# A change to a kernel

A Trainium2 kernel in Tile. Each change is traced through the code before it is run; then its result is given, and at the end why.

## The inputs

From the reference program:

~~~python
D_MODEL = 1024
BATCH = 1
SEQ = 256
DEPTH = 2
DEC_BATCH = 1
DEC_SEQ = 256
PAST_LEN = 128
GRID_W = 64
HEAD_DIM = 64
A_HEADS = D_MODEL // 256
A_V_DIM = 2 * HEAD_DIM
A_WIDTH = A_HEADS * A_V_DIM
B_HEADS = D_MODEL // 128
B_WIDTH = B_HEADS * HEAD_DIM
AB_IN = 3 * A_WIDTH + 3 * B_WIDTH
C_HEADS = D_MODEL // HEAD_DIM
C_KV_HEADS = C_HEADS // 4
C_GROUP = C_HEADS // C_KV_HEADS
C_IN = (C_HEADS + 2 * C_KV_HEADS) * HEAD_DIM
ROPE_AXIS_DIM = HEAD_DIM // 2
ROPE_THETA = 10000.0
NA_ROWS_MAX = 8
NA_COLS = 16
Q_BLOCK = 128
D_FF = 2816
NORM_EPS = 1e-6
N_EVEN = (DEPTH + 1) // 2
N_ODD = DEPTH // 2
kernel_name = 'hybrid_diff_na_axial_gqa_macaron_encoder'
_drawn_inputs = setup_inputs
def setup_inputs(seed: int = 0) -> dict:
    key = jax.random.key(seed)
    keys = jax.random.split(key, 32)
    def nrm(i, shape, scale):
        return scale * jax.random.normal(keys[i], shape, jnp.float32)
    def gain(i, shape):
        return 1.0 + 0.02 * jax.random.normal(keys[i], shape, jnp.float32)
    return {
        'x_prompt': nrm(0, (BATCH, SEQ, D_MODEL), 1.0),
        'x_sample': nrm(1, (DEC_BATCH, DEC_SEQ, D_MODEL), 1.0),
        'ffn1_norm': gain(2, (DEPTH, D_MODEL)),
        'ffn1_w_gate': nrm(3, (DEPTH, D_MODEL, D_FF), D_MODEL ** -0.5),
        'ffn1_w_up': nrm(4, (DEPTH, D_MODEL, D_FF), D_MODEL ** -0.5),
        'ffn1_w_down': nrm(5, (DEPTH, D_FF, D_MODEL), D_FF ** -0.5),
        'mix_norm': gain(6, (DEPTH, D_MODEL)),
        'ab_w_in': nrm(7, (N_EVEN, D_MODEL, AB_IN), D_MODEL ** -0.5),
        'ab_w_out': nrm(8, (N_EVEN, A_WIDTH + B_WIDTH, D_MODEL), (A_WIDTH + B_WIDTH) ** -0.5),
        'a_q_norm': gain(9, (N_EVEN, HEAD_DIM)),
        'a_k_norm': gain(10, (N_EVEN, HEAD_DIM)),
        'a_lambda_q1': nrm(11, (N_EVEN, HEAD_DIM), 0.1),
        'a_lambda_k1': nrm(12, (N_EVEN, HEAD_DIM), 0.1),
        'a_lambda_q2': nrm(13, (N_EVEN, HEAD_DIM), 0.1),
        'a_lambda_k2': nrm(14, (N_EVEN, HEAD_DIM), 0.1),
        'a_sub_norm': gain(15, (N_EVEN, A_V_DIM)),
        'b_q_norm': gain(16, (N_EVEN, HEAD_DIM)),
        'b_k_norm': gain(17, (N_EVEN, HEAD_DIM)),
        'b_rpb': nrm(18, (N_EVEN, B_HEADS, 2 * NA_ROWS_MAX - 1, 2 * NA_COLS - 1), 0.1),
        'c_w_in': nrm(19, (N_ODD, D_MODEL, C_IN), D_MODEL ** -0.5),
        'c_w_out': nrm(20, (N_ODD, C_HEADS * HEAD_DIM, D_MODEL), (C_HEADS * HEAD_DIM) ** -0.5),
        'c_q_norm': gain(21, (N_ODD, HEAD_DIM)),
        'c_k_norm': gain(22, (N_ODD, HEAD_DIM)),
        'ffn2_norm': gain(23, (DEPTH, D_MODEL)),
        'ffn2_w_gate': nrm(24, (DEPTH, D_MODEL, D_FF), D_MODEL ** -0.5),
        'ffn2_w_up': nrm(25, (DEPTH, D_MODEL, D_FF), D_MODEL ** -0.5),
        'ffn2_w_down': nrm(26, (DEPTH, D_FF, D_MODEL), D_FF ** -0.5),
        'final_norm': gain(27, (DEPTH, D_MODEL)),
    }
def setup_inputs(seed=0):
    import zlib
    import numpy as np
    out = dict(_drawn_inputs(seed))
    spreads = {}
    factors = {'ffn1_norm': 3.925,
     'mix_norm': 2.742,
     'a_q_norm': 4.968,
     'a_k_norm': 4.824,
     'a_lambda_k2': 2.714,
     'a_sub_norm': 5.149,
     'b_q_norm': 8.0,
     'b_k_norm': 8.0,
     'b_rpb': 4.661,
     'c_q_norm': 8.0,
     'c_k_norm': 8.0,
     'ffn2_norm': 5.307}
    for name, (base, spread) in spreads.items():
        noise = np.random.default_rng([zlib.crc32(name.encode()), seed]).standard_normal(out[name].shape)
        drawn = base * np.exp(spread * noise) if base else spread * noise
        out[name] = __import__('jax').numpy.asarray(drawn.astype(out[name].dtype))
    for name, factor in factors.items():
        out[name] = (out[name] * factor).astype(out[name].dtype)
    return out
~~~

## The kernel

This version passes the check below. Parts that the changes do not touch are left out, as marked.

~~~python
import math
from contextlib import ExitStack
import concourse.bass as bass
import concourse.tile as tile
from concourse import mybir
from concourse._compat import with_exitstack
F32 = mybir.dt.float32
F32R = mybir.dt.float32r
AF = mybir.ActivationFunctionType
ALU = mybir.AluOpType
AX = mybir.AxisListType
PSUM = bass.MemoryType.PSUM
P = 128
D = 1024
KC = D // P
T = 512
DFF = 2816
NFC = DFF // P
NH = 2
HF = NFC // NH
EPS = 1e-6
LAMBDA_INIT = 0.8 - 0.6 * math.exp(-0.3 * 0)
STAGES = 6
CST = {}
# ... lines 25 to 29 left out
NCST = _n
NPER = CST["lam"][0]
class WeightStream:
    def __init__(self, nc, raw_pool, pool, pieces):
        self.nc = nc
        self.raw_pool = raw_pool
        self.pool = pool
        self.pieces = pieces
        self.raw = {}
        self.ready = {}
        self.n_dma = 0
        self.n_split = 0
        self.n_use = 0
    def load_to(self, i):
        while self.n_dma <= min(i, len(self.pieces) - 1):
            src = self.pieces[self.n_dma]
            n = src.shape[1]
            t = self.raw_pool.tile([P, 2048], F32, tag="raw", name=f"raw{self.n_dma}")
            self.nc.sync.dma_start(t[:, :n], src)
            self.raw[self.n_dma] = (t, n)
            self.n_dma += 1
    def split_to(self, i):
        while self.n_split <= min(i, len(self.pieces) - 1):
            k = self.n_split
            self.load_to(k)
            t, n = self.raw.pop(k)
            hi = self.pool.tile([P, 2048], F32R, tag="wh", name=f"wh{k}")
            lo = self.pool.tile([P, 2048], F32R, tag="wl", name=f"wl{k}")
            self.nc.scalar.activation(hi[:, :n], t[:, :n], AF.Copy)
            self.nc.vector.tensor_tensor(lo[:, :n], t[:, :n], hi[:, :n].bitcast(F32), ALU.subtract)
            self.ready[k] = (hi, lo)
            self.n_split += 1
    def next(self, ahead=2):
        i = self.n_use
        self.n_use += 1
        self.split_to(i + ahead)
        self.load_to(i + ahead + 2)
        return self.ready.pop(i)
@with_exitstack
def hybrid_trunk_kernel(ctx, tc, x, cst, wgu1, wd1, wgu2, wd2, win_ab, wout_ab, win_c, wout_c, ali, nab, y):
    nc = tc.nc
    V, A, G, PE = nc.vector, nc.scalar, nc.gpsimd, nc.tensor
    per = ctx.enter_context(tc.tile_pool(name="per", bufs=1))
    rawp = ctx.enter_context(tc.tile_pool(name="rawp", bufs=2))
    wp = ctx.enter_context(tc.tile_pool(name="wp", bufs=3))
    sm = ctx.enter_context(tc.tile_pool(name="sm", bufs=4))
    acc_p = ctx.enter_context(tc.tile_pool(name="acc_p", bufs=3, space=PSUM))
    sc_p = ctx.enter_context(tc.tile_pool(name="sc_p", bufs=2, space=PSUM))
    tr_p = ctx.enter_context(tc.tile_pool(name="tr_p", bufs=2, space=PSUM))
    pv_p = ctx.enter_context(tc.tile_pool(name="pv_p", bufs=1, space=PSUM))
    ctx.enter_context(tc.manual_schedule())
    def acc(name):
        return acc_p.tile([P, T], F32, tag="acc", name=name)
    def trp(name):
        return tr_p.tile([P, T], F32, tag="tr", name=name)
    def small(w, name):
        return sm.tile([P, 8], F32, tag=name, name=name)[:, :w]
    pieces = []
    for l in range(2):
        for h in range(NH):
            pieces += [wgu1[l, h * HF + f] for f in range(HF)]
            pieces += [wd1[l, h, d] for d in range(KC)]
        if l == 0:
            pieces += [win_ab[i] for i in range(12)] + [wout_ab[i] for i in range(4)]
        else:
            pieces += [win_c[i] for i in range(6)] + [wout_c[i] for i in range(4)]
        for h in range(NH):
            pieces += [wgu2[l, h * HF + f] for f in range(HF)]
            pieces += [wd2[l, h, d] for d in range(KC)]
    ws = WeightStream(nc, rawp, wp, pieces)
    cs = per.tile([P, NPER], F32, name="cs")
    nc.sync.dma_start(cs, cst[:, :NPER])
    X = per.tile([P, KC, T], F32, name="X")
    for c in range(KC):
        nc.sync.dma_start(X[:, c, :], x[c])
    ws.load_to(1)
    def C(name, a=0, b=None):
        o, w = CST[name]
        return cs[:, o + a:o + (w if b is None else b)]
    ident = C("ident")
    def gain(norm, l, c):
        j = (norm * 2 + l) * KC + c
        return C("gain", j, j + 1)
    ones = per.tile([P, P], F32, name="ones")
    V.memset(ones, 1.0)
    mhalf = per.tile([P, 16], F32, name="mhalf")
    V.memset(mhalf, -0.5)
    def pow_rsqrt(out, var):
        G.tensor_tensor(out, var, mhalf[:, :out.shape[1]], ALU.pow)
    class Norm:
        def __init__(self, gains, finals=None):
            self.gains = gains
            self.finals = finals
        def feed(self, c):
            if c == 0:
                self.hi = per.tile([P, KC, T], F32R, tag="xh", name="xh")
                self.lo = per.tile([P, KC, T], F32R, tag="xl", name="xl")
                self.sums = [per.tile([P, T], F32, tag=f"sum{i}", name=f"sum{i}")
                             for i in range(1 if self.finals is None else 2)]
            g = self.gains[c]
            A.activation(self.hi[:, c], X[:, c], AF.Identity, scale=g)
            V.scalar_tensor_tensor(self.lo[:, c], in0=X[:, c], scalar=g, in1=self.hi[:, c].bitcast(F32),
                                   op0=ALU.mult, op1=ALU.subtract)
            for i, s in enumerate(self.sums):
                sc = 1.0 if i == 0 else self.finals[c]
                if c == 0:
                    A.activation(s, X[:, c], AF.Square, scale=sc)
                else:
                    q = per.tile([P, T], F32, tag="sq", name="sq")
                    A.activation(q, X[:, c], AF.Square, scale=sc)
                    V.tensor_tensor(s, s, q, ALU.add)
        def stats(self):
            ps = pv_p.tile([P, T], F32, tag="pv", name="stat")
            n = len(self.sums)
            for i, s in enumerate(self.sums):
                for j in range(4):
                    PE.matmul(ps[:, 4 * i + j:4 * i + j + 1], lhsT=s[:, j * P:(j + 1) * P], rhs=ones[:, 0:1],
                              start=True, stop=True)
            m = small(4, "m")
            V.tensor_scalar(m, ps[:, 0:4], 1.0 / D, EPS, op0=ALU.mult, op1=ALU.add)
            self.r = per.tile([P, 4], F32, tag="r", name="r")
            pow_rsqrt(self.r, m)
            self.s = self.r
            if n == 2:
# ... lines 154 to 161 left out
                self.s = per.tile([P, 4], F32, tag="s", name="s")
                V.tensor_tensor(self.s, q2, self.r, ALU.mult)
        def spread(self, r, pool, tag):
            dg = per.tile([P, 4, P], F32, tag="sq", name="dg")
            V.tensor_tensor(dg, ident.unsqueeze(1).to_broadcast([P, 4, P]),
                            r.unsqueeze(2).to_broadcast([P, 4, P]), ALU.mult)
            ps = pv_p.tile([P, T], F32, tag="pv", name="bc")
            PE.matmul(ps, lhsT=ones, rhs=dg.rearrange("p a b -> p (a b)"), start=True, stop=True)
            out = pool.tile([P, T], F32, tag=tag, name=tag, bufs=1)
            V.tensor_copy(out, ps)
            return out
    def product(ps, terms, first=True, last=True):
        n = len(terms)
        for i, (wh, wl, xh, xl) in enumerate(terms):
            PE.matmul(ps, lhsT=wh, rhs=xh, start=(first and i == 0), stop=False)
            PE.matmul(ps, lhsT=wh, rhs=xl, start=False, stop=False)
            PE.matmul(ps, lhsT=wl, rhs=xh, start=False, stop=(last and i == n - 1))
    def product_t(ps, terms, first=True, last=True):
        n = len(terms)
        for i, (xh, xl, wh, wl) in enumerate(terms):
            PE.matmul(ps, lhsT=xh, rhs=wh, start=(first and i == 0), stop=False)
            PE.matmul(ps, lhsT=xh, rhs=wl, start=False, stop=False)
            PE.matmul(ps, lhsT=xl, rhs=wh, start=False, stop=(last and i == n - 1))
    def ffn(norm, nxt, boundary=None):
        with tc.tile_pool(name="ffn", bufs=2, reuse_waits="tile") as fp:
            S = None
            for h in range(NH):
                acts = []
                for f in range(HF):
                    wh, wl = ws.next()
                    wh = wh.rearrange("p (g k f) -> p g k f", g=2, k=KC)
                    wl = wl.rearrange("p (g k f) -> p g k f", g=2, k=KC)
                    pss = []
                    for g in range(2):
                        ps = acc("gu")
                        product(ps, [(wh[:, g, k], wl[:, g, k], norm.hi[:, k], norm.lo[:, k]) for k in range(KC)])
                        pss.append(ps)
                        if h == 0 and f == 0 and g == 0:
                            norm.stats()
                    if h == 0 and f == 0:
                        S = norm.spread(norm.s, fp, "S")
                    gs = fp.tile([P, T], F32, tag="gs", name="gs")
                    V.tensor_tensor(gs, pss[0], S, ALU.mult)
                    sg = fp.tile([P, T], F32, tag="sg", name="sg")
                    A.activation(sg, gs, AF.Silu)
                    us = fp.tile([P, T], F32, tag="us", name="us")
                    V.tensor_tensor(us, pss[1], S, ALU.mult)
                    a32 = fp.tile([P, T], F32, tag="a32", name="a32")
                    V.tensor_tensor(a32, sg, us, ALU.mult)
                    ah = fp.tile([P, T], F32R, tag="ah", name="ah", bufs=HF + 3)
                    al = fp.tile([P, T], F32R, tag="al", name="al", bufs=HF + 3)
                    A.activation(ah, a32, AF.Copy)
                    V.tensor_tensor(al, a32, ah.bitcast(F32), ALU.subtract)
                    acts.append((ah, al))
                    if boundary is not None and h == 0:
                        if f == 1:
                            R = norm.spread(norm.r, fp, "R")
# ... lines 219 to 222 left out
                for d in range(KC):
                    wh, wl = ws.next()
                    wh = wh[:, :HF * P].rearrange("p (f d) -> p f d", f=HF)
                    wl = wl[:, :HF * P].rearrange("p (f d) -> p f d", f=HF)
# ... lines 227 to 231 left out
    class Interleave:
        def __init__(self, **buffers):
            self.now = 0.0
            self.free = buffers
            self.tasks = []
        def take(self, name):
            self.free[name] -= 1
            assert self.free[name] >= 0, name
        def give(self, name):
            self.free[name] += 1
        def add(self, gen):
            t = [gen, 0.0, None]
            if self.run(t):
                self.tasks.append(t)
        def run(self, t):
            r = next(t[0], None)
            if r is None:
                return False
            t[1], t[2] = self.now + r[0], r[1]
            return True
        def ready(self, t):
            return t[1] <= self.now and self.can(t)
        def can(self, t):
            if callable(t[2]):
                return t[2]()
            return t[2] is None or self.free[t[2]] > 0
        def step(self, force=False):
            for t in self.tasks:
                if self.ready(t):
                    break
            else:
                able = [t for t in self.tasks if self.can(t)]
                if not force or not able:
                    assert not force, "no task can run"
                    return False
                t = min(able, key=lambda t: t[1])
                self.now = max(self.now, t[1])
            if not self.run(t):
                self.tasks.remove(t)
            return True
        def need(self, name):
            while self.free[name] <= 0:
                self.step(True)
        def spent(self, us):
            self.now += us
    def in_proj_group(norm, w, req, stats, il):
        wh, wl = w
        wh = wh.rearrange("p (k n) -> p k n", k=KC)
        wl = wl.rearrange("p (k n) -> p k n", k=KC)
        ps = acc("ip")
        for j in range(2):
            t = 2 * req + j
            cols = slice(t * P, (t + 1) * P)
            for k in range(KC):
                product_t(ps[:, j * 256:(j + 1) * 256], [(norm.hi[:, k, cols], norm.lo[:, k, cols], wh[:, k], wl[:, k])],
                          k == 0, k == KC - 1)
                if k % 4 == 3:
                    il.spent(1.3)
                    if not (j == 1 and k == KC - 1):
                        il.step()
        if stats:
            norm.stats()
        return ps
    def out_proj(merged, nxt, il, korder):
        class Out:
            def __init__(self, d, w):
                self.d = d
                self.w = [a.rearrange("p (d k n) -> p d k n", d=2, k=KC) for a in w]
                self.ps = None
                self.left = list(korder)
            def some(self, n):
                done = 0
                while done < n and self.left and merged.ready(self.left[0]):
                    k = self.left.pop(0)
                    if self.ps is None:
                        self.ps = acc("op")
                    wh, wl = self.w
                    j = self.d % 2
                    product(self.ps, [(wh[:, j, k], wl[:, j, k], merged.hi[:, k], merged.lo[:, k])],
                            k == korder[0], not self.left)
                    il.spent(0.65)
                    done += 1
                if done and not self.left:
                    V.tensor_tensor(X[:, self.d], self.ps, X[:, self.d], ALU.add)
                    nxt.feed(self.d)
                return done
        w0 = ws.next()
        w1 = ws.next(1)
        outs = [Out(0, w0), Out(1, w0), Out(2, w1)]
        while il.tasks:
            if not il.step():
                for o in outs:
                    if o.some(2):
                        break
                else:
                    il.step(True)
        for i, o in enumerate(outs):
            o.some(KC)
            if i == 1:
                ws.split_to(ws.n_use + 1)
        Out(3, w1).some(KC)
        for dp in range(2, 4):
            w = ws.next()
            for j in range(2):
                Out(2 * dp + j, w).some(KC)
    class Merged:
        def __init__(self, pool, il):
            self.il = il
            self.hi = pool.tile([P, KC, T], F32R, name="mh", bufs=1)
            self.lo = pool.tile([P, KC, T], F32R, name="ml", bufs=1)
            self.at = {}
        def ready(self, c):
            t = max(self.at.get((c, r), 1e9) for r in range(2))
            return t < 1e9 and (not self.il.tasks or t + 3.0 <= self.il.now)
        def put(self, c, req, ps, scale=None):
            cols = slice(req * 256, (req + 1) * 256)
            self.at[c, req] = self.il.now
            h, l = self.hi[:, c, cols], self.lo[:, c, cols]
            if scale is None:
                A.activation(h, ps, AF.Copy)
                V.tensor_tensor(l, ps, h.bitcast(F32), ALU.subtract)
            else:
                A.activation(h, ps, AF.Identity, scale=scale)
                V.scalar_tensor_tensor(l, in0=ps, scalar=scale, in1=h.bitcast(F32), op0=ALU.mult, op1=ALU.subtract)
    def scores(il, qT, kT, pool, bias):
        sc = [sc_p.tile([P, T], F32, tag="sc", name="sc") for _ in range(2)]
        for qt in range(2):
            for j in range(2):
                PE.matmul(sc[j][:, qt * 256:(qt + 1) * 256], lhsT=qT[64 * j:64 * j + 64, qt * P:(qt + 1) * P],
                          rhs=kT[64 * j:64 * j + 64, :], start=True, stop=True)
        il.take("e")
        il.spent(1.7)
        e = pool.tile([P, 2, 2, 256], F32, tag="e", name="e")
        nm = small(4, "nm")
        sums = small(4, "sums")
        for j in range(2):
            if bias is None:
                V.tensor_reduce(nm[:, 2 * j:2 * j + 2], sc[j].rearrange("p (a k) -> p a k", a=2), AX.X,
                                ALU.max, negate=True)
            for qt in range(2):
                i = 2 * j + qt
                s = sc[j][:, qt * 256:(qt + 1) * 256]
                if bias is None:
                    A.activation(e[:, j, qt], s, AF.Exp, bias=nm[:, i:i + 1], accum_out=sums[:, i:i + 1])
                else:
                    V.tensor_tensor_reduce(e[:, j, qt], s, bias(j, qt), -1.0, 3.0e38, op0=ALU.add, op1=ALU.min,
                                           accum_out=nm[:, i:i + 1])
                    A.activation(e[:, j, qt], e[:, j, qt], AF.Exp, bias=nm[:, i:i + 1], scale=-1.0,
                                 accum_out=sums[:, i:i + 1])
        rec = small(4, "rec")
        V.reciprocal(rec, sums)
        return e, rec
    def transpose_probs(p, pool):
        tp = trp("pt")
        for kt in range(2):
            for qt in range(2):
                PE.transpose(tp[:, kt * 256 + qt * P:kt * 256 + (qt + 1) * P], p[:, qt, kt * P:(kt + 1) * P], ident)
        return tp
    def pair_unit(il, e, rec, pool, pt_bufs, values, put):
        for j in range(2):
            for qt in range(2):
                i = 2 * j + qt
                V.tensor_scalar(e[:, j, qt], e[:, j, qt], rec[:, i:i + 1], None, op0=ALU.mult)
        yield 7.0, "PT2"
        pts = []
        il.take("PT2")
        for j in range(2):
            tp = transpose_probs(e[:, j], pool)
            pt = pool.tile([P, 2, 256], F32, tag="PT", name="PT", bufs=pt_bufs)
            if j == 0:
                A.activation(pt.rearrange("p a b -> p (a b)"), tp, AF.Copy)
            else:
                V.tensor_copy(pt.rearrange("p a b -> p (a b)"), tp)
            pts.append(pt)
        il.give("e")
        il.spent(0.9)
        yield 3.0, None
        pv = pv_p.tile([P, T], F32, tag="pv", name="pv")
        for kt in range(2):
            for j in range(2):
                PE.matmul(pv[64 * j:64 * j + 64, :256], lhsT=values(kt, j), rhs=pts[j][:, kt], start=(kt == 0),
                          stop=(kt == 1), skip_group_check=True)
        il.give("PT2")
        il.spent(0.9)
        put(pv[:, :256])
    def mixer_ab(norm, nxt):
        with tc.tile_pool(name="ab", bufs=2, reuse_waits="tile") as ap:
            il = Interleave(T=2, qkT=3, e=2, PT=8, PT2=4, o=2)
            merged = Merged(ap, il)
            V_ = {}
            tabs = {}
            lamc = ap.tile([P, 256], F32, name="lamc", bufs=1)
            nc.sync.dma_start(lamc, cst[:, NPER:NPER + 256])
            lamp = ap.tile([P, 2, 64], F32, name="lamp", bufs=1)
            lamv = lamc.rearrange("p (a b d) -> p a b d", a=2, b=2)
            V.tensor_tensor(lamp, lamv[:, :, 0], lamv[:, :, 1], ALU.mult)
            lams = ap.tile([P, 2], F32, name="lams", bufs=1)
            V.tensor_reduce(lams, lamp, AX.X, ALU.add)
            lame = ap.tile([P, 2], F32, name="lame", bufs=1)
            A.activation(lame, lams, AF.Exp)
            coef = ap.tile([P, 4], F32, name="coef", bufs=1)
            V.memset(coef, 1.0)
            nl = ap.tile([P, 1], F32, name="nl", bufs=1)
            V.tensor_tensor(nl, lame[:, 1:2], lame[:, 0:1], ALU.subtract)
            for i in (2, 3):
                V.tensor_scalar(coef[:, i:i + 1], nl, 1.0, -LAMBDA_INIT, op0=ALU.mult, op1=ALU.add)
            asub = ap.tile([P, 1], F32, name="asub", bufs=1)
            V.tensor_scalar(asub, C("asub"), 1.0 - LAMBDA_INIT, None, op0=ALU.mult)
            qk = ap.tile([P, 4], F32, name="qkg", bufs=1)
# ... lines 441 to 443 left out
            def load_tab(key, src):
                t = ap.tile([P, 2, 256], F32, tag="tab", name="tab", bufs=4)
                nc.sync.dma_start(t, src)
                tabs[key] = t
            def v_group(ps, req, half, name):
                if name not in V_:
                    V_[name] = ap.tile([P, 4, 512], F32, tag="V", name=name, bufs=1)
                for j in range(2):
                    t = 2 * req + j
                    A.activation(V_[name][:, t, half * 256:(half + 1) * 256], ps[:, j * 256:(j + 1) * 256],
                                 AF.Identity, scale=norm.r[:, t:t + 1])
            def qk_prepare(ps, req, gq, unit):
                il.take("T")
                tt = ap.tile([P, 512], F32, tag="T", name="T")
                for j in range(2):
# ... lines 459 to 461 left out
                sq = per.tile([P, T], F32, tag="sq", name="tsq")
                A.activation(sq, tt, AF.Square)
                ss = small(8, "ss")
                V.tensor_reduce(ss, sq.rearrange("p (a d) -> p a d", d=64), AX.X, ALU.add)
                ms = small(8, "ms")
                V.tensor_scalar(ms, ss, 1.0 / 64, EPS, op0=ALU.mult, op1=ALU.add)
                rs = small(8, "rs")
                pow_rsqrt(rs, ms)
                V.tensor_tensor(tt.rearrange("p (a d) -> p a d", d=64), tt.rearrange("p (a d) -> p a d", d=64),
                                rs.unsqueeze(2).to_broadcast([P, 8, 64]), ALU.mult)
                yield 7.0, "qkT"
                il.take("qkT")
                tp = trp("qkt")
                for j in range(2):
                    for b in range(2):
                        PE.transpose(tp[:, b * 256 + j * P:b * 256 + (j + 1) * P],
                                     tt[:, j * 256 + b * P:j * 256 + (b + 1) * P], ident)
                qkT = ap.tile([P, 2, 256], F32, tag="qkT", name="qkT", bufs=3)
                for b in range(2):
                    A.activation(qkT[:, b], tp[:, b * 256:(b + 1) * 256], AF.Identity, scale=qk[:, gq + b:gq + b + 1])
                il.give("T")
                il.spent(0.45)
                yield 2.5, "e"
                yield from unit(qkT, req)
            def na_unit(hp):
                def run(qkT, req):
                    e, rec = scores(il, qkT[:, 0], qkT[:, 1], ap, lambda j, qt: tabs["n", 2 * hp + j][:, qt])
                    il.give("qkT")
                    yield from pair_unit(
                        il, e, rec, ap, 8,
                        lambda kt, j: V_["vb"][:, 2 * req + kt, (2 * hp + j) * 64:(2 * hp + j + 1) * 64],
                        lambda ps: merged.put(4 + hp, req, ps))
                return run
            def diff_unit(h):
                def run(qkT, req):
                    e, rec = scores(il, qkT[:, 0], qkT[:, 1], ap, lambda j, qt: tabs["d", h][:, qt])
                    il.give("qkT")
                    cf = small(4, "cf")
                    V.tensor_tensor(cf, rec, coef, ALU.mult)
                    for qt in range(2):
                        V.tensor_scalar(e[:, 1, qt], e[:, 1, qt], cf[:, 2 + qt:3 + qt], None, op0=ALU.mult)
                        V.scalar_tensor_tensor(e[:, 0, qt], in0=e[:, 0, qt], scalar=cf[:, qt:qt + 1],
                                               in1=e[:, 1, qt], op0=ALU.mult, op1=ALU.add)
                    yield 7.0, "PT"
                    il.take("PT")
                    tp = transpose_probs(e[:, 0], ap)
                    pt = ap.tile([P, 2, 256], F32, tag="PT", name="PT", bufs=8)
                    A.activation(pt.rearrange("p a b -> p (a b)"), tp, AF.Copy)
                    il.give("e")
                    il.spent(0.45)
                    yield 3.0, lambda: va_done.get(req, 1e9) + 2.0 <= il.now and il.free["o"] > 0
                    il.take("o")
                    pv = pv_p.tile([P, T], F32, tag="pv", name="pv")
                    for qt in range(2):
                        for kt in range(2):
                            PE.matmul(pv[:, qt * P:(qt + 1) * P], lhsT=pt[:, kt, qt * P:(qt + 1) * P],
                                      rhs=V_["va"][:, 2 * req + kt, h * P:(h + 1) * P],
                                      start=(kt == 0), stop=(kt == 1))
                    il.give("PT")
                    il.spent(1.0)
                    ss = small(2, "oss")
                    o = ap.tile([P, 2, P], F32, tag="o", name="o", bufs=2)
                    for qt in range(2):
                        A.activation(o[:, qt], pv[:, qt * P:(qt + 1) * P], AF.Square, accum_out=ss[:, qt:qt + 1])
                    ms = small(2, "oms")
                    V.tensor_scalar(ms, ss, 1.0 / P, EPS, op0=ALU.mult, op1=ALU.add)
                    rs = small(2, "ors")
                    pow_rsqrt(rs, ms)
                    for qt in range(2):
                        V.tensor_scalar(o[:, qt], pv[:, qt * P:(qt + 1) * P], rs[:, qt:qt + 1], None, op0=ALU.mult)
                    yield 5.0, None
                    tp = trp("ot")
                    for qt in range(2):
                        PE.transpose(tp[:, qt * P:(qt + 1) * P], o[:, qt], ident)
                    il.give("o")
                    il.spent(0.25)
                    merged.put(h, req, tp[:, :256], asub)
                return run
            va_done = {}
            for i in range(12):
                if i == 0:
                    load_tab(("n", 0), nab[0])
                    load_tab(("n", 1), nab[1])
                if 2 <= i < 5:
                    load_tab(("n", 2 * (i - 1)), nab[2 * (i - 1)])
                    load_tab(("n", 2 * (i - 1) + 1), nab[2 * (i - 1) + 1])
                if 5 <= i < 9:
                    load_tab(("d", i - 5), ali[i - 5])
                w = ws.next()
                for req in range(2):
                    ps = in_proj_group(norm, w, req, i == 0 and req == 0, il)
                    if i < 2:
                        v_group(ps, req, i, "vb")
                    elif i < 10:
                        il.need("T")
                        unit, g = (na_unit(i - 2), 2) if i < 6 else (diff_unit(i - 6), 0)
                        il.add(qk_prepare(ps, req, g, unit))
                    else:
                        v_group(ps, req, i - 10, "va")
                        if i == 11:
                            va_done[req] = il.now
                    il.step()
            out_proj(merged, nxt, il, [4, 5, 6, 7, 0, 1, 2, 3])
    def mixer_c(norm, nxt):
        with tc.tile_pool(name="cc", bufs=2, reuse_waits="tile") as ap:
            il = Interleave(T=2, qT=4, e=2, PT2=2)
            merged = Merged(ap, il)
            vt = ap.tile([P, 4, 256], F32, name="cv", bufs=1)
            kT = ap.tile([P, 4, T], F32, name="kT", bufs=1)
            rope = {}
            o0, o1 = CST["cq"][0], NCST
            ropec = ap.tile([P, o1 - o0], F32, name="ropec", bufs=1)
            nc.sync.dma_start(ropec, cst[:, o0:o1])
            def RC(name):
                o, w = CST[name]
                return ropec[:, o - o0:o - o0 + w]
            for nm in ("cq", "ck"):
                rc = ap.tile([P, 2, 64], F32, name=nm + "c", bufs=1)
                rsn = ap.tile([P, 2, 64], F32, name=nm + "s", bufs=1)
# ... lines 581 to 585 left out
            def roped(ps, req, nm):
                tt = ap.tile([P, 512], F32, tag="T", name="T")
# ... lines 588 to 591 left out
                sq = per.tile([P, T], F32, tag="sq", name="tsq")
# ... lines 593 to 600 left out
                a = ap.tile([P, 512], F32, tag="ra", name="ra")
                b = ap.tile([P, 512], F32, tag="rb", name="rb", bufs=1)
# ... lines 603 to 613 left out
            def k_prepare(ps, req):
                il.take("e")
                a, rs = roped(ps, req, "ck")
                kd = ap.tile([P, 2, 4, 2, 64], F32, tag="e", name="kd")
                for j in range(2):
                    for s in range(2):
                        V.tensor_tensor(kd[:, j, :, s], a[:, j * 256:(j + 1) * 256].rearrange("p (h d) -> p h d", d=64),
                                        rs[:, 4 * j:4 * j + 4].unsqueeze(2).to_broadcast([P, 4, 64]), ALU.mult)
                yield 9.0, None
                il.spent(0.9)
                for half in range(2):
                    tp = trp("kt")
                    for g in range(2):
                        for j in range(2):
                            PE.transpose(tp[:, g * 256 + j * P:g * 256 + (j + 1) * P],
                                         kd[:, j, 2 * half + g].rearrange("p s d -> p (s d)"), ident)
                    A.activation(kT[:, 2 * half:2 * half + 2, req * 256:(req + 1) * 256],
                                 tp.rearrange("p (g q) -> p g q", g=2), AF.Copy)
                il.give("e")
            def q_prepare(ps, req, kv):
                il.take("T")
                a, rs = roped(ps, req, "cq")
                av = a.rearrange("p (h d) -> p h d", d=64)
                V.tensor_tensor(av, av, rs.unsqueeze(2).to_broadcast([P, 8, 64]), ALU.mult)
                yield 9.0, "qT"
                il.take("qT")
                il.spent(0.45)
                tp = trp("qt")
                for b in range(2):
                    for j in range(2):
                        PE.transpose(tp[:, b * 256 + j * P:b * 256 + (j + 1) * P],
                                     a[:, j * 256 + b * P:j * 256 + (b + 1) * P], ident)
                qT = ap.tile([P, 2, 256], F32, tag="qT", name="qT", bufs=4)
                A.activation(qT.rearrange("p a b -> p (a b)"), tp, AF.Copy, scale=0.125)
                il.give("T")
                yield 2.5, "e"
                il.add(unit(qT, 0, req, kv))
                yield 1.0, "e"
                yield from unit(qT, 1, req, kv)
            def unit(qT, b, req, kv):
                e, rec = scores(il, qT[:, b], kT[:, kv, req * 256:(req + 1) * 256], ap, None)
                if b == 1:
                    il.give("qT")
                yield from pair_unit(il, e, rec, ap, 4,
                                     lambda kt, j: vt[:, 2 * req + kt, kv * 64:(kv + 1) * 64],
                                     lambda ps: merged.put(2 * kv + b, req, ps))
            for i in range(6):
                w = ws.next()
                for req in range(2):
                    ps = in_proj_group(norm, w, req, i == 0 and req == 0, il)
                    if i == 0:
                        il.need("e")
                        il.add(k_prepare(ps, req))
                    elif i == 1:
# ... lines 668 to 676 left out
    def gains(norm, l):
        return [gain(norm, l, c) for c in range(KC)]
    def finish(norm):
        norm.stats()
        R = norm.spread(norm.r, per, "sum0")
        for c in range(KC):
            V.scalar_tensor_tensor(X[:, c], in0=X[:, c], scalar=gain(3, 1, c), in1=R, op0=ALU.mult, op1=ALU.mult)
            nc.sync.dma_start(y[c], X[:, c])
    comb = per.tile([P, KC], F32, name="comb")
# ... lines 686 to 714 left out
def kernel(**inputs):
    import numpy as np
    import concourse.bacc as bacc
    from concourse.bass_utils import run_bass_kernel_spmd
    f32 = np.float32
    a = {k: np.asarray(v) for k, v in inputs.items()}
    con = np.ascontiguousarray
    x = con(np.concatenate([a["x_prompt"][0], a["x_sample"][0]], 0).T).reshape(KC, P, T)
    def gate_up(g, u):
        w = np.stack([g, u], 1).reshape(2, 2, KC, P, NFC, P)
        return con(w.transpose(0, 4, 3, 1, 2, 5)).reshape(2, NFC, P, 2 * KC * P)
    def down(w):
        w = w.reshape(2, NH, HF, P, KC, P)
        return con(w.transpose(0, 1, 4, 3, 2, 5)).reshape(2, NH, KC, P, HF * P)
    def in_proj(w, cols):
        w = w[:, cols].reshape(KC, P, -1, 256)
        return con(w.transpose(2, 1, 0, 3)).reshape(-1, P, KC * 256)
    def out_proj(w):
        w = w.reshape(KC, P, 4, 2, P)
        return con(w.transpose(2, 1, 3, 0, 4)).reshape(4, P, 2 * KC * P)
# ... lines 735 to 749 left out
    row, col = pos // 64, pos % 64
# ... lines 751 to 759 left out
    cos = np.tile(np.cos(ang).astype(f32).reshape(256, 1, 32), (1, 2, 1)).reshape(256, 64)
    sn = np.sin(ang).astype(f32).reshape(256, 32)
    sin = np.concatenate([-sn, sn], 1)
    def tok(t):
        return con(t.reshape(2, P, 64).transpose(1, 0, 2)).reshape(P, 128)
    def rows(v):
        return np.broadcast_to(v[None, :], (P, v.shape[0]))
# ... lines 767 to 769 left out
    parts = {
# ... lines 771 to 773 left out
        "qk": np.stack([np.tile(a[k][0], 2) for k in ("a_q_norm", "a_k_norm", "b_q_norm", "b_k_norm")], 1),
# ... lines 775 to 788 left out
    args = [nc.dram_tensor(k, v.shape, F32, kind="ExternalInput").ap() for k, v in arrays.items()]
    args.append(nc.dram_tensor("y", (KC, P, T), F32, kind="ExternalOutput").ap())
# ... lines 791 to 796 left out
~~~

## The check

Each version is built for the chip and then run in the instruction-level simulator with its race detector on. The run must end, and the outputs must be finite and agree with the reference within bounds. A version can fail by a data race, a semaphore race, a deadlock, NaN or inf, wrong values, a read of memory that it has not written, or a refusal by the build. The simulator fills memory that was never written with NaN and refuses most reads of bytes that still belong to an earlier tile. Tile gives a tile its slot at its first write; tiles of one tag take their slots in the order in which the code first writes them, while other ready work may be reordered; a deadlock over slots is found when the kernel is built.

## Change 1, to the kernel above

~~~diff
--- before.py
+++ after.py
@@ -40,6 +40,7 @@
         self.n_dma = 0
         self.n_split = 0
         self.n_use = 0
+        self.col = 0
     def load_to(self, i):
         while self.n_dma <= min(i, len(self.pieces) - 1):
             src = self.pieces[self.n_dma]
@@ -48,22 +49,34 @@
             self.nc.sync.dma_start(t[:, :n], src)
             self.raw[self.n_dma] = (t, n)
             self.n_dma += 1
-    def split_to(self, i):
-        while self.n_split <= min(i, len(self.pieces) - 1):
-            k = self.n_split
-            self.load_to(k)
-            t, n = self.raw.pop(k)
+    def split_some(self, i, cols):
+        if self.n_split > min(i, len(self.pieces) - 1):
+            return False
+        k = self.n_split
+        self.load_to(k)
+        t, n = self.raw[k]
+        if self.col == 0:
             hi = self.pool.tile([P, 2048], F32R, tag="wh", name=f"wh{k}")
             lo = self.pool.tile([P, 2048], F32R, tag="wl", name=f"wl{k}")
-            self.nc.scalar.activation(hi[:, :n], t[:, :n], AF.Copy)
-            self.nc.vector.tensor_tensor(lo[:, :n], t[:, :n], hi[:, :n].bitcast(F32), ALU.subtract)
             self.ready[k] = (hi, lo)
+        hi, lo = self.ready[k]
+        c = slice(self.col, min(self.col + cols, n))
+        self.nc.scalar.activation(hi[:, c], t[:, c], AF.Copy)
+        self.nc.vector.tensor_tensor(lo[:, c], t[:, c], hi[:, c].bitcast(F32), ALU.subtract)
+        self.col += cols
+        if self.col >= n:
+            self.col = 0
             self.n_split += 1
+            del self.raw[k]
+        return True
+    def split_to(self, i):
+        while self.split_some(i, 2048):
+            pass
     def next(self, ahead=2):
         i = self.n_use
         self.n_use += 1
         self.split_to(i + ahead)
-        self.load_to(i + ahead + 2)
+        self.load_to(i + 4)
         return self.ready.pop(i)
 @with_exitstack
 def hybrid_trunk_kernel(ctx, tc, x, cst, wgu1, wd1, wgu2, wd2, win_ab, wout_ab, win_c, wout_c, ali, nab, y):
@@ -240,14 +253,14 @@
         def give(self, name):
             self.free[name] += 1
         def add(self, gen):
-            t = [gen, 0.0, None]
+            t = [gen, 0.0, None, True]
             if self.run(t):
                 self.tasks.append(t)
         def run(self, t):
             r = next(t[0], None)
             if r is None:
                 return False
-            t[1], t[2] = self.now + r[0], r[1]
+            t[1], t[2], t[3] = self.now + r[0], r[1], len(r) == 2
             return True
         def ready(self, t):
             return t[1] <= self.now and self.can(t)
@@ -256,6 +269,9 @@
                 return t[2]()
             return t[2] is None or self.free[t[2]] > 0
         def step(self, force=False):
+            for t in [t for t in self.tasks if not t[3]]:
+                if self.ready(t) and not self.run(t):
+                    self.tasks.remove(t)
             for t in self.tasks:
                 if self.ready(t):
                     break
@@ -287,6 +303,7 @@
                           k == 0, k == KC - 1)
                 if k % 4 == 3:
                     il.spent(1.3)
+                    ws.split_some(ws.n_use + 1, 512)
                     if not (j == 1 and k == KC - 1):
                         il.step()
         if stats:
@@ -315,7 +332,7 @@
                     V.tensor_tensor(X[:, self.d], self.ps, X[:, self.d], ALU.add)
                     nxt.feed(self.d)
                 return done
-        w0 = ws.next()
+        w0 = ws.next(1)
         w1 = ws.next(1)
         outs = [Out(0, w0), Out(1, w0), Out(2, w1)]
         while il.tasks:
@@ -378,21 +395,25 @@
                                            accum_out=nm[:, i:i + 1])
                     A.activation(e[:, j, qt], e[:, j, qt], AF.Exp, bias=nm[:, i:i + 1], scale=-1.0,
                                  accum_out=sums[:, i:i + 1])
+        return e, sums
+    def inverse(sums):
         rec = small(4, "rec")
         V.reciprocal(rec, sums)
-        return e, rec
+        return rec
     def transpose_probs(p, pool):
         tp = trp("pt")
         for kt in range(2):
             for qt in range(2):
                 PE.transpose(tp[:, kt * 256 + qt * P:kt * 256 + (qt + 1) * P], p[:, qt, kt * P:(kt + 1) * P], ident)
         return tp
-    def pair_unit(il, e, rec, pool, pt_bufs, values, put):
+    def pair_unit(il, e, sums, pool, pt_bufs, values, put):
+        yield 4.0, None, 0
+        rec = inverse(sums)
         for j in range(2):
             for qt in range(2):
                 i = 2 * j + qt
                 V.tensor_scalar(e[:, j, qt], e[:, j, qt], rec[:, i:i + 1], None, op0=ALU.mult)
-        yield 7.0, "PT2"
+        yield 2.0, "PT2"
         pts = []
         il.take("PT2")
         for j in range(2):
@@ -405,7 +426,7 @@
             pts.append(pt)
         il.give("e")
         il.spent(0.9)
-        yield 3.0, None
+        yield 3.0, "pv"
         pv = pv_p.tile([P, T], F32, tag="pv", name="pv")
         for kt in range(2):
             for j in range(2):
@@ -416,7 +437,7 @@
         put(pv[:, :256])
     def mixer_ab(norm, nxt):
         with tc.tile_pool(name="ab", bufs=2, reuse_waits="tile") as ap:
-            il = Interleave(T=2, qkT=3, e=2, PT=8, PT2=4, o=2)
+            il = Interleave(T=2, qkT=3, e=2, PT=8, PT2=4, o=2, pv=1)
             merged = Merged(ap, il)
             V_ = {}
             tabs = {}
@@ -467,9 +488,10 @@
                 V.tensor_scalar(ms, ss, 1.0 / 64, EPS, op0=ALU.mult, op1=ALU.add)
                 rs = small(8, "rs")
                 pow_rsqrt(rs, ms)
+                yield 5.0, None, 0
                 V.tensor_tensor(tt.rearrange("p (a d) -> p a d", d=64), tt.rearrange("p (a d) -> p a d", d=64),
                                 rs.unsqueeze(2).to_broadcast([P, 8, 64]), ALU.mult)
-                yield 7.0, "qkT"
+                yield 2.0, "qkT"
                 il.take("qkT")
                 tp = trp("qkt")
                 for j in range(2):
@@ -485,32 +507,34 @@
                 yield from unit(qkT, req)
             def na_unit(hp):
                 def run(qkT, req):
-                    e, rec = scores(il, qkT[:, 0], qkT[:, 1], ap, lambda j, qt: tabs["n", 2 * hp + j][:, qt])
+                    e, sums = scores(il, qkT[:, 0], qkT[:, 1], ap, lambda j, qt: tabs["n", 2 * hp + j][:, qt])
                     il.give("qkT")
                     yield from pair_unit(
-                        il, e, rec, ap, 8,
+                        il, e, sums, ap, 8,
                         lambda kt, j: V_["vb"][:, 2 * req + kt, (2 * hp + j) * 64:(2 * hp + j + 1) * 64],
                         lambda ps: merged.put(4 + hp, req, ps))
                 return run
             def diff_unit(h):
                 def run(qkT, req):
-                    e, rec = scores(il, qkT[:, 0], qkT[:, 1], ap, lambda j, qt: tabs["d", h][:, qt])
+                    e, sums = scores(il, qkT[:, 0], qkT[:, 1], ap, lambda j, qt: tabs["d", h][:, qt])
                     il.give("qkT")
+                    yield 4.0, None, 0
                     cf = small(4, "cf")
-                    V.tensor_tensor(cf, rec, coef, ALU.mult)
+                    V.tensor_tensor(cf, inverse(sums), coef, ALU.mult)
                     for qt in range(2):
                         V.tensor_scalar(e[:, 1, qt], e[:, 1, qt], cf[:, 2 + qt:3 + qt], None, op0=ALU.mult)
                         V.scalar_tensor_tensor(e[:, 0, qt], in0=e[:, 0, qt], scalar=cf[:, qt:qt + 1],
                                                in1=e[:, 1, qt], op0=ALU.mult, op1=ALU.add)
-                    yield 7.0, "PT"
+                    yield 2.5, "PT"
                     il.take("PT")
                     tp = transpose_probs(e[:, 0], ap)
                     pt = ap.tile([P, 2, 256], F32, tag="PT", name="PT", bufs=8)
                     A.activation(pt.rearrange("p a b -> p (a b)"), tp, AF.Copy)
                     il.give("e")
                     il.spent(0.45)
-                    yield 3.0, lambda: va_done.get(req, 1e9) + 2.0 <= il.now and il.free["o"] > 0
+                    yield 3.0, lambda: va_done.get(req, 1e9) + 2.0 <= il.now and il.free["o"] > 0 and il.free["pv"] > 0
                     il.take("o")
+                    il.take("pv")
                     pv = pv_p.tile([P, T], F32, tag="pv", name="pv")
                     for qt in range(2):
                         for kt in range(2):
@@ -527,9 +551,11 @@
                     V.tensor_scalar(ms, ss, 1.0 / P, EPS, op0=ALU.mult, op1=ALU.add)
                     rs = small(2, "ors")
                     pow_rsqrt(rs, ms)
+                    yield 3.0, None, 0
                     for qt in range(2):
                         V.tensor_scalar(o[:, qt], pv[:, qt * P:(qt + 1) * P], rs[:, qt:qt + 1], None, op0=ALU.mult)
-                    yield 5.0, None
+                    il.give("pv")
+                    yield 1.5, None
                     tp = trp("ot")
                     for qt in range(2):
                         PE.transpose(tp[:, qt * P:(qt + 1) * P], o[:, qt], ident)
@@ -547,7 +573,7 @@
                     load_tab(("n", 2 * (i - 1) + 1), nab[2 * (i - 1) + 1])
                 if 5 <= i < 9:
                     load_tab(("d", i - 5), ali[i - 5])
-                w = ws.next()
+                w = ws.next(1)
                 for req in range(2):
                     ps = in_proj_group(norm, w, req, i == 0 and req == 0, il)
                     if i < 2:
@@ -564,7 +590,7 @@
             out_proj(merged, nxt, il, [4, 5, 6, 7, 0, 1, 2, 3])
     def mixer_c(norm, nxt):
         with tc.tile_pool(name="cc", bufs=2, reuse_waits="tile") as ap:
-            il = Interleave(T=2, qT=4, e=2, PT2=2)
+            il = Interleave(T=2, qT=4, e=2, PT2=2, pv=1)
             merged = Merged(ap, il)
             vt = ap.tile([P, 4, 256], F32, name="cv", bufs=1)
             kT = ap.tile([P, 4, T], F32, name="kT", bufs=1)
@@ -651,14 +677,14 @@
                 yield 1.0, "e"
                 yield from unit(qT, 1, req, kv)
             def unit(qT, b, req, kv):
-                e, rec = scores(il, qT[:, b], kT[:, kv, req * 256:(req + 1) * 256], ap, None)
+                e, sums = scores(il, qT[:, b], kT[:, kv, req * 256:(req + 1) * 256], ap, None)
                 if b == 1:
                     il.give("qT")
-                yield from pair_unit(il, e, rec, ap, 4,
+                yield from pair_unit(il, e, sums, ap, 4,
                                      lambda kt, j: vt[:, 2 * req + kt, kv * 64:(kv + 1) * 64],
                                      lambda ps: merged.put(2 * kv + b, req, ps))
             for i in range(6):
-                w = ws.next()
+                w = ws.next(1)
                 for req in range(2):
                     ps = in_proj_group(norm, w, req, i == 0 and req == 0, il)
                     if i == 0:
~~~

### Trace

1. Hunks in order.
- `WeightStream`: `self.col`; `split_some` splits a piece by columns (tags wh, wl, raw); `split_to` loops over it; `next` loads to `i + 4` whatever `ahead` is.
- `Interleave`: tasks carry a fourth field; `step` first runs every ready three-element yield.
- `in_proj_group`: `ws.split_some(ws.n_use + 1, 512)` after each four k.
- `out_proj`: `w0 = ws.next(1)`.
- `scores` returns `sums`; `inverse` makes `rec` later.
- `pair_unit`, `qk_prepare`, `diff_unit`: extra yields, and a `pv` count of 1 for the one-slot tag "pv".
- Both mixers: `ws.next(1)`.

2. Does the column split cover every byte? For win and wout pieces n = 2048: trips at col 0, 512, 1024, 1536, then col = 2048 >= n, so `n_split` rises and `raw[k]` goes. `split_to` uses 2048 columns; for a down piece n = 11*128 = 1408 and the slice is 0:1408. A group has four calls per req. The first req finishes piece i+2; in the second, `n_split` = i+3 exceeds `n_use + 1` = i+2 and the call returns False. No piece is left half split at `next`. The operands are the old ones with narrower slices.

3. wh/wl, three slots. In group i, piece i is read, i+1 is ready, and i+2 takes the slot of i-1, whose matmuls are already written. In `out_proj`, with first piece o: w0 = o, w1 = o+1, and `next(1)` for w1 splits o+2 into the slot of the last in-projection piece. `ws.split_to(ws.n_use + 1)` then splits o+3 into w0's slot after Out(0) and Out(1) are drained. The later `next()` splits o+4 into w1's slot after Out(3). Three suffice.

4. raw, two slots: does `load_to(i + 4)` overrun? On entry to a mixer, `next(1)` at i leaves pieces to i+1 split and has i+2, i+3 and now i+4 loading. That is three unsplit pieces for two slots: the DMA of raw i+4 is written before the split of i+2 that frees its slot. The old code had i+3 and i+4 only, so this is a real departure.

5. Is it a cycle? The DMA is on the sync queue; the split of i+2 is on ScalarE and VectorE in the first req of group i. That split needs raw i+2, loaded earlier, and wh/wl slots already free (step 3). Nothing in front of it on those engines reads raw i+4. The engines run independent streams, as the Trainium skill's architecture page states. Only later sync DMAs wait behind the held one. The same shape already stands in the printed code: at i = 3 `load_tab` writes tab n4 into the slot of n0 while the unit added at (2, req 1) has not yet written its `scores`. A sync DMA written ahead of its slot's last reader is therefore no deadlock by itself.

6. Do tabs and raws together close a loop? At i = 5 the queue holds d0, waiting for the scores of unit (4, 1), then raw 9, waiting for split 7 in group 5. Raw 9 is needed by split 9 in group 7. Unit (4, 1) becomes ready for scores after about 5 + 2 + 2.5 us; a group of one req takes 5.2, so its scores fall near (6, 0), ahead of group 7. Tasks are served oldest first. Raw 8, needed in group 6, was queued at i = 4, ahead of d0. At i = 3 likewise raw 7 is behind n4, which needs unit (2, 1), written about (4, 0), and raw 7 is first used in group 5. In `out_proj`, raw o+5 waits for split o+3, which needs nothing later on the sync queue. The exact positions depend on the time model, so this remains the weak point, with about one group of margin.

7. Scheduler. `len(r) == 2` marks counted yields; three-element ones resume without any `take`, so the first loop of `step` cannot overdraw a count. Those tasks always yield again, so the tasks do not run out before the forced branch. Can "no task can run" fire? The only long holder of `pv` is the diff unit between its matmuls and `il.give("pv")`; its condition there is None, so it is always able. At `out_proj`, req 1 diff tasks need `va_done + 2.0`; chunks 4 to 7 are merged by then, so `o.some(2)` spends 1.3 per call, and req 0 tasks can be forced too.

8. pv slot. Formerly each user finished with the tile before yielding. Now the diff unit reads pv after `yield 3.0, None, 0`. Could another tile of that tag be first written in between? `pair_unit` now yields `"pv"` and runs without a break through `put`; the diff lambda tests `il.free["pv"] > 0` before its take. `norm.stats()` runs only at i == 0, req == 0, when no diff task exists. Nothing in the printed `out_proj` uses it before the tasks end. In mixer_c `pv` is declared and never taken.

9. Small tiles, four slots per tag. `sums` lives from `scores` to `inverse`; "e" = 2 bounds the live ones at two. `rs` in `qk_prepare` lives across 5.0 us under T = 2. `ors` is under pv = 1. `rec`, `cf` are written and used in one stretch. The scratch "sq" is read by the reduction before the new yield.

10. Values and names. `inverse` applies the same reciprocal to the same sums; `coef` is multiplied as before. Callers pass `sums` in place of `rec` in all three units. `ws` is in the closure of `in_proj_group`. No arithmetic changes. Left out: parts of qk_prepare, roped and mixer_c, none of them printed in the diff.

11. Weighing: no new unwritten read, no lost wait. The riskiest access is the third raw load ahead of its slot's reader; it is closed by `ws.split_some(ws.n_use + 1, 512)`, which frees the slot on engines that do not wait for that DMA. A build that refused writes ahead of release would also meet the tab loads. The forecast is a pass, with deadlock as the main alternative.

Verdict before the run: it passes the check (chance of passing: 75 in 100).

### Result

The version passed the check.

## Why change 1 passed

A near version deadlocked:

~~~text
DeadlockException: Deadlock detected!
Tile raw54_4719 (needed by I-4720, InstDMACopy from kernel.py::49) is waiting for a slot of tag 'raw' of pool 'rawp' (bufs=2); all of that tag's slots are held by raw52_4359, raw53_4555.
Tile pv_4690 (needed by I-4691, InstMatmult from kernel.py::540) is waiting for a slot of tag 'pv' (without tag= or offset=, a tile's tag is its name) of pool 'pv_p' (bufs=1); all of that tag's slots are held by pv_4665.
If the tiles on a line above must be live at the same time, raise bufs= for their tag or give some of them another tag.
  line 815, in kernel: with tile.TileContext(nc) as tc:
~~~

From that version to this one:

~~~diff
--- before.py
+++ after.py
@@ -427,5 +427,5 @@
         il.give("e")
         il.spent(0.9)
-        yield 3.0, None
+        yield 3.0, "pv"
         pv = pv_p.tile([P, T], F32, tag="pv", name="pv")
         for kt in range(2):
@@ -438,5 +438,5 @@
     def mixer_ab(norm, nxt):
         with tc.tile_pool(name="ab", bufs=2, reuse_waits="tile") as ap:
-            il = Interleave(T=2, qkT=3, e=2, PT=8, PT2=4, o=2)
+            il = Interleave(T=2, qkT=3, e=2, PT=8, PT2=4, o=2, pv=1)
             merged = Merged(ap, il)
             V_ = {}
@@ -533,6 +533,7 @@
                     il.give("e")
                     il.spent(0.45)
-                    yield 3.0, lambda: va_done.get(req, 1e9) + 2.0 <= il.now and il.free["o"] > 0
+                    yield 3.0, lambda: va_done.get(req, 1e9) + 2.0 <= il.now and il.free["o"] > 0 and il.free["pv"] > 0
                     il.take("o")
+                    il.take("pv")
                     pv = pv_p.tile([P, T], F32, tag="pv", name="pv")
                     for qt in range(2):
@@ -554,4 +555,5 @@
                     for qt in range(2):
                         V.tensor_scalar(o[:, qt], pv[:, qt * P:(qt + 1) * P], rs[:, qt:qt + 1], None, op0=ALU.mult)
+                    il.give("pv")
                     yield 1.5, None
                     tp = trp("ot")
@@ -589,5 +591,5 @@
     def mixer_c(norm, nxt):
         with tc.tile_pool(name="cc", bufs=2, reuse_waits="tile") as ap:
-            il = Interleave(T=2, qT=4, e=2, PT2=2)
+            il = Interleave(T=2, qT=4, e=2, PT2=2, pv=1)
             merged = Merged(ap, il)
             vt = ap.tile([P, 4, 256], F32, name="cv", bufs=1)
~~~

The place most likely to break was the one slot of tag "pv" (`pv_p` has `bufs=1`). The change puts `yield 3.0, None, 0` between the diff unit's matmuls into `pv` and its last reads, the `V.tensor_scalar(o[:, qt], pv[...` lines. During that yield another task can run and first-write a new "pv" tile, while the readers that would free the slot come later in the written order.

The near version did that. Its message says `pv_4690`, needed by a matmul, waits while `pv_4665` holds the only slot. The lines that differ are exactly the count: `pv=1`, `il.free["pv"] > 0` and `il.take("pv")` before the tile, `il.give("pv")` after the last read, and `yield 3.0, "pv"` in `pair_unit`. `pair_unit` needs no take, since it runs from that yield through `put` without another yield.

The raw line in the message is likely a consequence: `raw54_4719` waits for slots held by `raw52_4359` and `raw53_4555`, whose splits stand behind the stuck work on in-order engines. The passing version keeps the same raw loads.

On a chip. No chip run of this version is shown, and a pass in the simulator leaves that open.

The trace in hindsight. The forecast was right. Step 8 decided it: it names the new yield, both gates and `norm.stats()`. Step 11 nevertheless ranks the raw loads as "The riskiest access"; the near version's differing lines are all about pv. Step 11 also says the split is what "frees the slot on engines that do not wait for that DMA"; that holds here, but in the near version raw stood in the message as well.

Step 9 holds: `scores` takes "e" before it makes `sums`, and each unit gives "e" back only after `inverse`, so the count bounds the live ones at two. No printed number in the trace is wrong.

Step 6 rested on estimated times and admitted it; the pass settles that raws and tabs close no loop when built.

To carry over. When a new yield splits the use of a tile whose tag has one slot, check that every task able to allocate that tag meanwhile is gated until the last reader is written.
